# A change to a kernel

A Trainium2 kernel in raw Bass. Each change is traced through the code before it is run; then its result is given, and at the end why.

## The inputs

From the reference program:

~~~python
D_MODEL = 1024
BATCH = 1
SEQ = 512
DEPTH = 2
CHUNK = 64
Q_BLOCK = 128
EPS = 1e-6
ROPE_THETA = 10000.0
CONV_DIM = D_MODEL
CONV_W = 3
SSD_HEADS = 16
SSD_HEAD_DIM = 64
SSD_DIM = SSD_HEADS * SSD_HEAD_DIM
SSD_GROUPS = 2
SSD_STATE = 64
SSD_CONV_W = 4
SSD_CONV_DIM = SSD_DIM + 2 * SSD_GROUPS * SSD_STATE
IN_EVEN = 3 * CONV_DIM + SSD_DIM + SSD_CONV_DIM + SSD_HEADS
MIX_EVEN = CONV_DIM + SSD_DIM
DIFF_HEADS = 8
DIFF_HEAD_DIM = 64
D_FF = 2816
N_EXPERTS = 8
TOP_K = 2
MOE_BLOCK = 128
N_EVEN = (DEPTH + 1) // 2
N_ODD = DEPTH // 2
kernel_name = "hybrid_conv_ssd_diffattn_moe_trunk"
~~~

The reference program's inputs, by name, type and shape:

~~~text
x: float32 [1, 512, 1024]
even_norm_mix: float32 [1, 1024]
even_w_in: float32 [1, 1024, 5392]
even_conv_w: float32 [1, 3, 1024]
ssd_conv_w: float32 [1, 4, 1280]
ssd_conv_b: float32 [1, 1280]
ssd_dt_bias: float32 [1, 16]
ssd_a_log: float32 [1, 16]
ssd_d: float32 [1, 16]
ssd_norm_g: float32 [1, 1024]
even_w_out: float32 [1, 2048, 1024]
even_norm_ffn: float32 [1, 1024]
ffn_w_gate: float32 [1, 1024, 2816]
ffn_w_up: float32 [1, 1024, 2816]
ffn_w_down: float32 [1, 2816, 1024]
odd_norm_mix: float32 [1, 1024]
attn_w_qkv: float32 [1, 1024, 3072]
attn_q_norm: float32 [1, 64]
attn_k_norm: float32 [1, 64]
attn_lambda_q1: float32 [1, 64]
attn_lambda_k1: float32 [1, 64]
attn_lambda_q2: float32 [1, 64]
attn_lambda_k2: float32 [1, 64]
attn_sub_norm: float32 [1, 128]
attn_w_o: float32 [1, 1024, 1024]
odd_norm_ffn: float32 [1, 1024]
moe_w_router: float32 [1, 1024, 8]
moe_w_gate: float32 [1, 8, 1024, 2816]
moe_w_up: float32 [1, 8, 1024, 2816]
moe_w_down: float32 [1, 8, 2816, 1024]
~~~

## The kernel

This version passes the check below. Parts that the changes do not touch are left out, as marked.

~~~python
import math
import numpy as np
import concourse.bass as bass
from concourse import mybir
F32 = mybir.dt.float32
F32R = mybir.dt.float32r
I32 = mybir.dt.int32
U32 = mybir.dt.uint32
ALU = mybir.AluOpType
ACT = mybir.ActivationFunctionType
AX = mybir.AxisListType
P = 128
D = 1024
SEQ = 512
NT = SEQ // P
KD = D // P
# ... lines 17 to 19 left out
XBC_TILES = (D + 4 * SSD_N) // P
COL_CG, COL_HV, COL_Z, COL_XBC = D, 2 * D, 3 * D, 4 * D
COL_END = 4 * D + XBC_TILES * P + SSD_HEADS
# ... lines 23 to 27 left out
FF = 2816
FT = FF // P
HALF_FT = FT // 2
HALF_UNITS = (HALF_FT + 1) // 2
E = 8
CAP = 160
MAXPASS = (2 * SEQ + E * (CAP - 1)) // CAP
# ... lines 35 to 41 stand in the diff
UNIT = KD * P
U_XBC = 0
U_DT = U_XBC + XBC_TILES
U_Z = U_DT + 1
U_A = U_Z + 8
U_OUT = U_A + 3 * KD
U_FF = U_OUT + 16
# ... lines 49 to 53 left out
R_CONV, R_SCONV, R_SBIAS = 0, 3 * KD, 3 * KD + 4 * XBC_TILES
N_ROWS = R_SBIAS + XBC_TILES
def build_trunk(nc, t, y_dram, h_slots):
    base = (nc.sbuf_base + 63) // 64 * 64
    top = nc.sbuf_usable_end
    def place(name, shape, dtype, offset):
        n = int(np.prod(shape[1:])) * 4
        assert base + offset + n <= top, (name, base + offset + n - top)
        return nc.alloc_sbuf_tensor_at(name, shape, dtype, offset=base + offset), offset + n
    K4 = 4096
    x_sb, o = place("x_sb", [P, NT, D], F32, 0)
    act_a_hi, o = place("act_a_hi", [P, KD, SEQ], F32R, o)
    act_a_lo, o_b = place("act_a_lo", [P, KD, SEQ], F32R, o)
    act_b_hi, o = place("act_b_hi", [P, KD, SEQ], F32R, o_b)
    act_b_lo, o = place("act_b_lo", [P, KD, SEQ], F32R, o)
# ... lines 69 to 71 left out
    gain, o = place("gain", [P, D], F32, o)
    htmp, o = place("htmp", [P, D], F32, o)
    ident, o = place("ident", [P, P], F32, o)
    t_incl, o = place("t_incl", [P, P], F32, o)
    t_gt, o = place("t_gt", [P, P], F32, o)
    ones, o = place("ones", [P, P], F32, o)
# ... lines 78 to 81 left out
    xbcT, o = place("xbcT", [P, XBC_TILES, SEQ], F32, scratch)
    zs, o = place("zs", [P, NT, D], F32, o)
    xs, o = place("xs", [P, D], F32, o)
    b_tok, o = place("b_tok", [P, P], F32, o)
    xdt, o = place("xdt", [P, D], F32, o)
    xw, o = place("xw", [P, D], F32, o)
# ... lines 88 to 95 left out
    conv_acc, cg_sb = htmp[:, 0:SEQ], htmp[:, SEQ:2 * SEQ]
    o_xs = scratch + XBC_TILES * SEQ * 4 + NT * D * 4
    xbc_in, o2 = place("xbc_in", [P, 2, 516], F32, o_xs)
    xbc_acc, o2 = place("xbc_acc", [P, 2, SEQ], F32, o2)
    dt_rows, o2 = place("dt_rows", [P, SEQ], F32, o2)
    rows_sb, o2 = place("rows_sb", [P, P], F32, o2)
    htmp2, o2 = place("htmp2", [P, D], F32, scratch + XBC_TILES * SEQ * 4)
    normed = (htmp, htmp2)
    ff_hi, o = place("ff_hi", [P, HALF_FT, SEQ], F32R, scratch)
# ... lines 105 to 125 left out
    ps = nc.alloc_psum_tensor("ps", [P, 8, 512], F32)
# ... lines 127 to 129 left out
    def sem(name):
        sems[name] = nc.alloc_semaphore(name)
        return sems[name]
# ... lines 133 to 196 left out
    w_router, o = place("w_router", [P, KD, E], F32, scratch + 57344)
# ... lines 198 to 203 left out
    def load_expert_round(sp, e, r):
        wg, wu, wd = w_slots[r % WSLOTS]
        c = slice(2 * P * r, 2 * P * (r + 1))
        for dst, src in ((wg, t["moe_w_gate"][0][e, :, c]), (wu, t["moe_w_up"][0][e, :, c]),
                         (wd, t["moe_w_down"][0][e, c, :])):
            sp.dma_start(dst[:], src.rearrange("(k p) n -> p k n", p=P)).then_inc(w_in[r % WSLOTS], 16)
# ... lines 210 to 212 left out
    def _(sp):
        rows = [(t["even_conv_w"][0].rearrange("j (f p) -> (j f) p", p=P), R_CONV, 3 * KD),
                (t["ssd_conv_w"][0].rearrange("j (f p) -> (j f) p", p=P), R_SCONV, 4 * XBC_TILES),
                (t["ssd_conv_b"].rearrange("o (f p) -> (o f) p", p=P), R_SBIAS, XBC_TILES)]
        for tt in range(NT):
            sp.dma_start(x_sb[:, tt, :], t["x"][0, tt * P:(tt + 1) * P, :]).then_inc(x_in[tt], 16)
# ... lines 219 to 233 left out
        for u in range(N_UNITS):
# ... lines 235 to 248 left out
            if u == U_FF + 2 * FF_HALF - 6:
# ... lines 250 to 256 left out
                sp.dma_start(w_router[:], t["moe_w_router"][0].rearrange("(k p) e -> p k e", p=P)).then_inc(moe_in, 16)
# ... lines 258 to 262 left out
    def _(pe):
# ... lines 264 to 290 left out
        def of(hi, lo, k0=0):
            return lambda k, tt: (hi[:, k - k0, tt * P:(tt + 1) * P], lo[:, k - k0, tt * P:(tt + 1) * P])
        def turn(n, tt, source):
            pe.wait_ge(h_ready, NT * n + tt + 1)
            for half in range(2):
                i = 8 * n + 2 * tt + half
                bank = 4 + (2 * tt + half) % 4
                if 2 * tt + half >= 4:
                    pe.wait_ge(lo_ev, i - 3)
                for j in range(4):
                    c = (4 * half + j) * P
                    mm = pe.transpose(ps[:, bank, j * P:(j + 1) * P], source(tt)[:, c:c + P], ident[:])
                mm.then_inc(turned, 1)
# ... lines 304 to 307 left out
        def first_features(n, u0):
            turn(n, 0, normed_tile)
            turn(n, 1, normed_tile)
            for half in range(2):
                turned_parts(n, 2 * half + 1)
                cut = slice(256 * half, 256 * half + 256)
# ... lines 314 to 349 left out
        pe.transpose(ps[:, 5, 0:N_ROWS], rows_sb[0:N_ROWS, :], ident[0:N_ROWS, 0:N_ROWS]).then_inc(rows_turned, 1)
# ... lines 351 to 356 left out
        for tt in range(NT):
            mm = pe.transpose(ps[:, 5, tt * P:(tt + 1) * P], dt_rows[:, tt * P:(tt + 1) * P], ident[:])
        mm.then_inc(dt_turned, 1)
# ... lines 360 to 363 left out
        def ssd_first(c):
# ... lines 365 to 374 left out
            pe.transpose(ps[:, 5, 0:P], xbcT[:, KD, ts], ident[:]).then_inc(xs_turned, 1)
# ... lines 376 to 379 left out
            for g in range(2):
                r = slice(64 * g, 64 * g + 64)
                pe.drain()
                mm = pe.matmul(ps[:, 5, 192 + P * g:192 + P * g + P], xbcT[r, KD, ts], xbcT[r, KD + 1, ts],
                               start=True, stop=True)
            mm.then_inc(ssd_small, 1)
# ... lines 386 to 393 left out
        def ssd_second(c):
# ... lines 395 to 403 left out
            if c >= 1:
                for g in range(2):
                    r = slice(64 * g, 64 * g + 64)
                    mm = pe.matmul(ps[:, 6 + g, :], xbcT[r, KD + 1, ts], state[r, :], start=True, stop=True)
            if c < NT - 1:
                pe.wait_ge(es_ready, c + 1)
                for g in range(2):
                    r = slice(64 * g, 64 * g + 64)
                    mm = pe.matmul(ps[r, 5, :], b_tok[:, r], xw[:, 512 * g:512 * g + 512], start=True, stop=True)
            mm.then_inc(ssd_out, 1)
# ... lines 414 to 430 left out
        def turn_y(i, tile):
            if (i, tile) == (0, NT - 1):
                pe.wait_ge(y_evac, NT)
            if i in (1, 2) and tile in (1, 3):
                turn(1, 2 * i - 2 + tile // 2, lambda tt: zs[:, tt, :])
            if (i, tile) == (4, 0):
                turned_parts(1, NT - 1)
# ... lines 438 to 469 left out
        for i, source in enumerate((q_tok, k_tok)):
            for pair in range(PAIRS):
# ... lines 472 to 474 left out
                for tt in range(NT):
                    mm = pe.transpose(ps[:, n % 4, tt * P:(tt + 1) * P],
                                      source[:, tt, pair * P:(pair + 1) * P], ident[:])
                mm.then_inc(qk_turned, 1)
# ... lines 479 to 481 left out
        for n in range(N + 3):
            if n < N:
# ... lines 484 to 487 left out
                for m in range(2):
# ... lines 489 to 492 left out
                    mm = pe.matmul(ps[:, b, w - 64:w], att_small[r, 0:P], att_small[r, P:P + 64],
                                   start=False, stop=True, skip_group_check=True)
                mm.then_inc(scores_done, 1)
            if 2 <= n < N + 2:
# ... lines 497 to 500 left out
                for b in range(i + 1):
                    mm = pe.transpose(ps[:, 4 + n % 2, b * P:(b + 1) * P],
                                      diff[:, n % 2, b * P:(b + 1) * P], ident[:])
                mm.then_inc(diff_turned, 1)
            if n >= 3:
# ... lines 506 to 509 left out
                for b in range(i + 1):
                    mm = pe.matmul(ps[:, 6 + (n - 3) % 2, 0:P], diffT[:, (n - 3) % 2, b * P:(b + 1) * P],
                                   v_tok[:, b, pair * P:(pair + 1) * P], start=(b == 0), stop=(b == i))
                mm.then_inc(heads_out, 1)
# ... lines 514 to 517 left out
    def _(act):
        made = [0]
        def high_parts(upto):
            while made[0] <= min(upto, N_UNITS - 1):
# ... lines 522 to 525 left out
                act.activation(w_hi[:, u % HL_SLOTS, 0:size(u)], raw[:, u % RAW_SLOTS, 0:size(u)],
                               ACT.Copy).then_inc(hi_done, 1)
# ... lines 528 to 531 left out
        def root_mean_squares(k, tile_ready):
            for tt in range(NT):
# ... lines 534 to 538 left out
                act.activation(stat[:, 8 * k + 4 + tt:8 * k + 5 + tt], stat[:, 8 * k + tt:8 * k + tt + 1], ACT.Sqrt,
                               scale=1.0 / D, bias=stat[:, 60:61]).then_inc(rms_done, 1)
        def turned_high(n, hi, u0, scale=1.0):
            for tt in range(NT):
                if tt == 1:
                    high_parts(u0 + AHEAD)
                for half in range(2):
                    i = 8 * n + 2 * tt + half
                    act.wait_ge(turned, i + 1)
                    act.activation(hi[:, 4 * half:4 * half + 4, tt * P:(tt + 1) * P],
                                   ps[:, 4 + (2 * tt + half) % 4, :].rearrange("p (a b) -> p a b", a=4),
                                   ACT.Copy, scale=scale).then_inc(hi_ev, 1)
        def load_root_table():
            act.activation(stat[:, 62:63], stat[:, 60:61], ACT.Sqrt)
        squares = ps[:, 0:2, :].rearrange("p a b -> p (a b)")
# ... lines 554 to 558 left out
        for f in range(XBC_TILES + 1):
            if f < XBC_TILES:
# ... lines 561 to 563 left out
                act.activation(xbc_in[:, f % 2, 3:515], ps[:, f % 4, :], ACT.Copy).then_inc(xbc_evac, 1)
            if f >= 1:
                act.wait_ge(xbc_conv, f)
                act.activation(xbcT[:, f - 1, :], xbc_acc[:, (f - 1) % 2, :], ACT.Silu).then_inc(xbc_silu, 1)
        after(U_DT)
        act.activation(dt_rows[:], ps[:, 4, :], ACT.Copy).then_inc(dt_evac, 1)
        for g in range(2):
# ... lines 571 to 574 left out
            for tt in range(NT):
                act.activation(zs[:, tt, 512 * g:512 * g + 512], ps[:, 4 * g + tt, :], ACT.Silu).then_inc(z_evac, 1)
# ... lines 577 to 579 left out
        def ssd_first(c):
# ... lines 581 to 587 left out
            act.activation(b_tok[:], ps[:, 5, 0:P], ACT.Copy).then_inc(xs_evac, 1)
# ... lines 589 to 592 left out
            if c == 0:
                act.wait_ge(y_zeroed, 32 * ((y_dram.shape[0] + P - 1) // P))
# ... lines 595 to 606 left out
        for a in range(KD):
# ... lines 608 to 610 left out
            act.activation(cg_sb, ps[:, 0, :], ACT.Copy).then_inc(cg_evac, 1)
# ... lines 612 to 618 left out
            act.activation(act_b_hi[:, a, :], conv_acc, ACT.Copy).then_inc(ya_hi, 1)
# ... lines 620 to 622 left out
        act.activation(stat[:, 48:56], stat[:, 40:48], ACT.Sqrt, scale=2.0 / D,
                       bias=stat[:, 60:61]).then_inc(y_rms, 1)
# ... lines 625 to 633 left out
        for half in range(2):
            u0 = U_FF + half * FF_HALF
            for f in range(HALF_FT):
# ... lines 637 to 640 left out
                act.activation(ff_gate[:, n % 2, :], ps[:, 2 * (n % 2), :], ACT.Silu).then_inc(ff_silu, 1)
# ... lines 642 to 645 left out
                act.activation(ff_hi[:, f, :], ff_val[:, n % 2, :], ACT.Copy).then_inc(ff_hi_done, 1)
# ... lines 647 to 653 left out
        for g in range(6):
# ... lines 655 to 657 left out
            if g < 4:
                for tt in range(NT):
# ... lines 660 to 664 left out
                    act.activation(head_ss[:, 8:16], head_ss[:, 0:8], ACT.Sqrt, scale=1.0 / HD,
                                   bias=stat[:, 60:61]).then_inc(qk_root, 1)
            else:
                for tt in range(NT):
                    act.activation(v_tok[:, tt, 512 * (g - 4):512 * (g - 4) + 512], ps[:, 4 * (g % 2) + tt, :],
                                   ACT.Copy).then_inc(v_evac, 1)
        for n in range(16):
            act.wait_ge(qk_turned, n + 1)
            act.activation((qT, kT)[n // 8][:, n % 8, :], ps[:, n % 4, :], ACT.Copy).then_inc(qk_evac, 1)
        items = [(pair, i) for pair in range(PAIRS) for i in reversed(range(NT))]
        N = len(items)
        for n in range(N + 3):
            if n < N:
# ... lines 678 to 682 left out
                for m in range(2):
                    act.activation(probs[:, n % 2, m, 0:w], ps[:, 2 * (n % 2) + m, 0:w], ACT.Exp, scale=SCALE,
                                   bias=soft[:, n % 2, m:m + 1], accum_out=soft[:, n % 2, 2 + m:3 + m])
                    act.drain().then_inc(exp_done, 1)
            if 2 <= n < N + 2:
# ... lines 688 to 692 left out
                act.activation(diffT[:, n % 2, 0:w], ps[:, 4 + n % 2, 0:w], ACT.Copy).then_inc(diffT_ready, 1)
# ... lines 694 to 700 left out
        act.activation(head_ss[:, 32:64], head_ss[:, 0:32], ACT.Sqrt, scale=1.0 / P,
                       bias=stat[:, 60:61]).then_inc(o_rms, 1)
# ... lines 703 to 706 left out
    def _(pool):
# ... lines 708 to 742 left out
        def log_decays(c, h):
# ... lines 744 to 746 left out
            pool.tensor_tensor(dtri[:, h % 2], t_incl[:].unsqueeze(1).to_broadcast([P, 4, P]),
                               d.unsqueeze(2).to_broadcast([P, 4, P]), ALU.mult).then_inc(dtri_ready, 1)
# ... lines 749 to 764 left out
        pool.iota(iota_e, [[1, 8]], base=0, channel_multiplier=0, allow_small_or_imprecise_dtypes=True)
        pool.iota(iota_w, [[1, 16]], base=0, channel_multiplier=0, allow_small_or_imprecise_dtypes=True)
# ... lines 767 to 779 left out
    def _(dve):
# ... lines 781 to 795 left out
        def turned_low(n, tt, hi, lo, scale=1.0):
# ... lines 797 to 804 left out
        def add_to_x(g, last_unit, c0):
            dve.wait_ge(unit_used, last_unit + 1)
            for tt in range(NT):
                xx = x_sb[:, tt, c0:c0 + 512]
                dve.tensor_tensor(xx, ps[:, 4 * (g % 2) + tt, :], xx, ALU.add).then_inc(acc_evac, 1)
# ... lines 810 to 816 left out
        for f in range(XBC_TILES):
# ... lines 818 to 823 left out
            for j in range(1, 4):
                dve.drain()
                ins = dve.scalar_tensor_tensor(acc, src[:, j:j + 512], w[j], acc, ALU.mult, ALU.add)
            ins.then_inc(xbc_conv, 1)
# ... lines 828 to 872 left out
        def ssd_second(c):
# ... lines 874 to 883 left out
            if c < NT - 1:
                if c == 0:
                    dve.tensor_copy(state[:], ps[:, 5, :]).then_inc(state_ready, 1)
                else:
# ... lines 888 to 891 left out
                    dve.tensor_tensor(state[:], ps[:, 5, :], state[:], ALU.add).then_inc(state_ready, 1)
# ... lines 893 to 924 left out
        for c in range(NT):
            for g in range(2):
                z = zs[:, c, 512 * g:512 * g + 512]
                ins = dve.scalar_tensor_tensor(z, z, stat[:, 48 + 2 * c + g:49 + 2 * c + g],
                                               gain[:, 512 * g:512 * g + 512], ALU.mult, ALU.mult)
            ins.then_inc(h_ready, 1)
# ... lines 931 to 973 left out
        for g in range(4):
            dst, i = (q_tok, k_tok)[g // 2], g // 2
            for tt in range(NT):
                n = 4 * g + tt
                bank = ps[:, 4 * (g % 2) + tt, :].rearrange("p (h d) -> p h d", h=8)
# ... lines 979 to 982 left out
                dve.reduce_sum(head_ss[:, 0:8], sq_tmp[:].rearrange("p (h d) -> p h d", h=8),
                               AX.X).then_inc(qk_rms, 1)
# ... lines 985 to 987 left out
                dve.tensor_tensor(tmp[:, :, 32:64], bank[:, :, 0:32],
                                  s3[:, 32:64].unsqueeze(1).to_broadcast([P, 8, 32]), ALU.mult).then_inc(acc_evac, 1)
# ... lines 990 to 992 left out
                dve.reciprocal(head_ss[:, 16:24], head_ss[:, 8:16])
                dve.drain()
                dve.tensor_tensor(dst[:, tt, 512 * (g % 2):512 * (g % 2) + 512].rearrange("p (h d) -> p h d", h=8),
                                  tot, head_ss[:, 16:24].unsqueeze(2).to_broadcast([P, 8, HD]),
# ... lines 997 to 1001 left out
        for n in range(N + 3):
            if n < N:
# ... lines 1004 to 1007 left out
                for m in range(2):
                    dve.reduce_max(s2[:, 6 + m:7 + m], ps[:, 2 * (n % 2) + m, 0:w], AX.X)
# ... lines 1010 to 1016 left out
            if 1 <= n <= N:
# ... lines 1018 to 1022 left out
                dve.reciprocal(s2[:, 4:6], s2[:, 2:4])
# ... lines 1024 to 1029 left out
                dve.scalar_tensor_tensor(diff[:, b, 0:w], probs[:, b, 1, 0:w], s2[:, 5:6], diff[:, b, 0:w],
                                         ALU.mult, ALU.add).then_inc(diff_ready, 1)
        dve.tensor_scalar(small[:, 63:64], small[:, 63:64], 1.0 - LAMBDA_INIT, None, ALU.mult)
        dve.wait_ge(o_rms, 1)
        dve.reciprocal(head_ss[:, 32:64], head_ss[:, 32:64])
        dve.drain()
        for tt in range(NT):
            v = o_tok[:, tt, :].rearrange("p (h d) -> p h d", h=8)
            dve.tensor_tensor(v, v, head_ss[:, 32 + 8 * tt:40 + 8 * tt].unsqueeze(2).to_broadcast([P, 8, P]),
# ... lines 1039 to 1045 left out
    return dict(x_sb=x_sb, sem=sem, place=place, ps=ps, gain=gain, gain_in=gain_in, ident=ident, ones=ones,
                t_incl=t_incl, stat=stat, w_slots=w_slots, w_in=w_in, moe_in=moe_in, w_router=w_router,
                rt=rt, idx=idx, top_i=top_i, pass_t=pass_t, load_expert_round=load_expert_round)
def build_experts(nc, out, y_dram, h_slots, x_sb, sem, place, ps, gain, gain_in, ident, ones, t_incl, stat,
                  w_slots, w_in, moe_in, w_router, rt, idx, top_i, pass_t, load_expert_round):
    CAP2 = CAP - P
    o = 4 * NT * D * 4
    hT, _ = place("hT", [P, KD, SEQ], F32, o)
    xT, o = place("xT", [P, KD, CAP], F32, o)
# ... lines 1055 to 1060 stand in the diff
    y_rows, o = place("y_rows_sb", [P, D], F32, o)
# ... lines 1062 to 1068 stand in the diff
    chosen, onehot = cut(80, 8), cut(96, 64)
# ... lines 1070 to 1075 stand in the diff
    steps = cut(448, 128)
    slot_i, slot_y, npass_i = idx[:, 0:8], idx[:, 8:16], idx[:, 16:17]
    eps = stat[:, 60:61]
    rms, h_made = sem("moe_rms"), sem("h_made")
    h_turned, hT_made, routed = sem("h_turned"), sem("hT_made"), sem("routed")
    gate_diff, gate_exp, sel_made, ranked = sem("gate_diff"), sem("gate_exp"), sem("sel_made"), sem("ranked")
    slots_made, passes_made, scattered = sem("slots_made"), sem("passes_made"), sem("scattered")
    rows_got, pool_step = sem("rows_got"), sem("pool_step")
    x_turned, x_copied, xT_made = sem("x_turned"), sem("x_copied"), sem("xT_made")
    tile_done, silu_done, hid_made = sem("tile_done"), sem("silu_done"), sem("hid_made")
# ... lines 1086 to 1091 stand in the diff
    def last_use(s):
        return s + WSLOTS * (uses(s) - 1)
    def n_passes(eng):
        return eng.value_load(npass_i[0:1, :], min_val=E, max_val=MAXPASS)
    block = nc.Block()
# ... lines 1097 to 1105 stand in the diff
            with sp.If(w < n):
                e = sp.value_load(pass_t[0:1, 0, bass.ds(w, 1)], min_val=0, max_val=E - 1)
                for r in range(EARLY, ROUNDS):
                    s = r % WSLOTS
# ... lines 1110 to 1116 stand in the diff
                                     ).then_inc(rows_got, 16)
                    if r == 5:
                        sp.wait_ge(y_copied, w * 2 + 2)
                        sp.dma_start(y_dram[bass.ds(w * CAP, P), :], y_rows[:]).then_inc(y_stored, 16)
                        sp.dma_start(y_dram[bass.ds(w * CAP + P, CAP2), :], y_rows2[0:CAP2, :]).then_inc(y_stored, 16)
                    if r == 9:
                        sp.wait_ge(y_stored, w * 32 + 32)
                        sp.sem_inc(y_free, 1)
            with sp.If(w < n - 1):
                e = sp.value_load(pass_t[0:1, 0, bass.ds(w + 1, 1)], min_val=0, max_val=E - 1)
                for r in range(EARLY):
                    sp.wait_ge(down_done, w * ROUNDS + (ROUNDS + last_use(r) + 1))
                    load_expert_round(sp, e, r)
        sp.wait_ge(y_copied, 2 * n + 2)
        sp.dma_start(y_dram[bass.ds(n * CAP, P), :], y_rows[:]).then_inc(y_stored, 16)
        sp.dma_start(y_dram[bass.ds(n * CAP + P, CAP2), :], y_rows2[0:CAP2, :]).then_inc(y_stored, 16)
        for tt in range(NT):
            sp.wait_ge(out_made, tt + 1)
            sp.dma_start(out[0, tt * P:(tt + 1) * P, :], x_sb[:, tt, :]).then_inc(out_stored, 16)
        sp.wait_ge(out_stored, 16 * NT)
    @block.tensor
# ... lines 1138 to 1144 stand in the diff
                if 2 * tt + half >= 4:
                    pe.wait_ge(hT_made, 2 * tt + half - 3)
                for j in range(4):
                    c = (4 * half + j) * P
# ... lines 1149 to 1168 stand in the diff
            mm.then_inc(x_turned, 1)
        def turn_x_rest():
            for k in range(KD):
# ... lines 1172 to 1185 stand in the diff
            def hidden(f):
                s = (f // 2) % WSLOTS
                c = (f % 2) * P
                b = 3 + f % 3
                if f % 2 == 0:
                    pe.wait_ge(w_in[s], w * (48 * uses(s)) + 48 * (f // 2 // WSLOTS + 1))
                pe.wait_ge(hid_made, w * FT + (FT, FT - 2, FT - 1)[f] if f < 3 else w * FT + (FT + f - 2))
                for i in range(2):
                    for k in range(KD):
                        mm = pe.matmul(ps[:, b, i * CAP:i * CAP + width], w_slots[s][i][:, k, c:c + P],
                                       xT[:, k, 0:width], start=(k == 0), stop=(k == KD - 1))
                mm.then_inc(tile_done, 1)
            def down(r):
                pe.wait_ge(hid_made, w * FT + (FT + 2 * r + 2))
                for f in (2 * r, 2 * r + 1):
                    for d in range(KD):
                        mm = pe.matmul(ps[:, d // 3, (d % 3) * CAP:(d % 3) * CAP + width],
                                       w_slots[r % WSLOTS][2][:, f % 2, d * P:(d + 1) * P], hid[:, f, 0:width],
                                       start=(f == 0 and d % 3 == 0), stop=(f == FT - 1), skip_group_check=True)
                mm.then_inc(down_done, 1)
            pe.wait_ge(xT_made, w + 1)
            for r in range(ROUNDS):
                if r == 7:
                    pe.wait_ge(x_copied, w * 2 + 3)
                hidden(2 * r)
                hidden(2 * r + 1)
                if r == 1:
                    pe.wait_ge(acc_read, w + 1)
                    pe.wait_ge(x_copied, w * 2 + 2)
                    turn_y(0, P)
                if r == 2:
                    pe.wait_ge(y_copied, w * 2 + 1)
# ... lines 1218 to 1224 stand in the diff
                if r >= 1:
                    down(r - 1)
            down(ROUNDS - 1)
        with pe.Fori(0, MAXPASS) as w:
            with pe.If(w < n):
                kind = pe.value_load(pass_t[0:1, 1, bass.ds(w, 1)], min_val=0, max_val=len(WIDTHS) - 1)
                for i, width in enumerate(WIDTHS):
                    with pe.If(kind == i):
# ... lines 1233 to 1259 stand in the diff
                for f in range(FT):
                    act.wait_ge(tile_done, w * FT + f + 1)
                    act.wait_ge(hid_made, w * FT + (f + FT - 1))
                    act.activation(silu_g[:, f % 2, :], ps[:, 3 + f % 3, 0:CAP], ACT.Silu).then_inc(silu_done, 1)
                    if f == 4:
                        act.wait_ge(y_turned, w * 2 + 1)
                        act.wait_ge(y_free, w + 1)
                        copy_y(y_rows, P)
# ... lines 1268 to 1304 stand in the diff
            dve.max(tops[:, 8 * tt:8 * tt + 8], lg)
        dve.drain()
        for tt in range(NT):
            dve.max_index(top_i[:, tt, :], tops[:, 8 * tt:8 * tt + 8], logits[:, 8 * tt:8 * tt + 8])
        top3 = tops.rearrange("p (t k) -> p t k", t=NT)
        dve.tensor_tensor(gdiff[:, 0:4].unsqueeze(2), top3[:, :, 1:2], top3[:, :, 0:1], ALU.subtract
                          ).then_inc(gate_diff, 1)
        dve.drain()
# ... lines 1313 to 1318 stand in the diff
        dve.tensor_tensor(sel, onehot[:, 0:32], onehot[:, 32:64], ALU.add).then_inc(sel_made, 1)
# ... lines 1320 to 1331 stand in the diff
            dve.scalar_tensor_tensor(nb, cnt, float(CAP * k), nb, ALU.is_gt, ALU.add)
        dve.drain()
        dve.tensor_tensor_scan(end, ones8, nb, 0.0, ALU.mult, ALU.add)
        dve.drain()
        dve.tensor_tensor(first, end, nb, ALU.subtract)
        dve.drain()
        r3 = rank.rearrange("p (t e) -> p t e", t=NT)
        dve.scalar_tensor_tensor(r3, first.unsqueeze(1).to_broadcast([P, NT, E]), float(CAP), r3, ALU.mult, ALU.add)
        dve.drain()
        dve.tensor_tensor(work.rearrange("p (k j) -> p k j", k=2), onehot.rearrange("p (k j) -> p k j", k=2),
                          rank.unsqueeze(1).to_broadcast([P, 2, 32]), ALU.mult)
        dve.drain()
        dve.reduce_sum(slot_f, work.rearrange("p (j e) -> p j e", j=8), AX.X)
        dve.drain()
        dve.tensor_scalar(slot_i, slot_f, -1.0, None, ALU.add)
        dve.tensor_scalar(slot_y, slot_f, float(CAP - 1), None, ALU.add)
# ... lines 1348 to 1352 left out
        dve.scalar_tensor_tensor(held, first, float(CAP), cnt, ALU.mult, ALU.add)
        dve.drain()
        dve.reduce_sum(pass_e, steps.rearrange("p (e w) -> p w e", e=8), AX.X)
# ... lines 1356 to 1358 left out
        dve.tensor_scalar(pass_n, iota_w, -float(CAP), held[:, 0:1], ALU.mult, ALU.add)
        for e in range(E - 1):
            dve.drain()
            dve.scalar_tensor_tensor(pass_n, s3[:, e, :], step_held[:, e:e + 1], pass_n, ALU.mult, ALU.add)
        dve.drain()
        dve.tensor_scalar(pass_k, pass_n, float(WIDTHS[0]), None, ALU.is_gt)
        for width in WIDTHS[1:-1]:
            dve.drain()
# ... lines 1367 to 1373 stand in the diff
        n = n_passes(dve)
        def copy_x_main():
            for h in range(2):
                ins = dve.tensor_copy(xT_next[:, 4 * h:4 * h + 4, 0:P], ps[:, 6 + h, :].rearrange("p (a b) -> p a b", a=4))
            ins.then_inc(x_copied, 1)
# ... lines 1379 to 1390 stand in the diff
                    dve.wait_ge(silu_done, w * FT + f + 1)
                    dve.tensor_tensor(hid[:, f, :], ps[:, 3 + f % 3, CAP:2 * CAP], silu_g[:, f % 2, :],
                                      ALU.mult).then_inc(hid_made, 1)
                    if f == 12:
                        dve.wait_ge(x_turned, w * 2 + 3)
                        copy_x_main()
                    if f == 16:
                        dve.wait_ge(x_turned, w * 2 + 4)
                        copy_x_rest()
                dve.drain()
                dve.tensor_copy(xT[:], xT_next[:]).then_inc(xT_made, 1)
                dve.wait_ge(down_done, w * ROUNDS + 2 * ROUNDS)
                for b in range(3):
                    m = min(3, KD - 3 * b)
# ... lines 1405 to 1418 stand in the diff
          "odd_norm_mix", "attn_w_qkv", "attn_q_norm", "attn_k_norm", "attn_lambda_q1", "attn_lambda_k1",
          "attn_lambda_q2", "attn_lambda_k2", "attn_sub_norm", "attn_w_o", "odd_norm_ffn",
          "moe_w_router", "moe_w_gate", "moe_w_up", "moe_w_down"]
def build(nc, t, out):
    y_dram = nc.dram_tensor("y_rows", ((MAXPASS + 1) * CAP, D), F32, kind="Internal").ap()
    h_slots = nc.dram_tensor("h_slots", ((MAXPASS + 1) * CAP, D), F32, kind="Internal").ap()
    build_experts(nc, out, y_dram, h_slots, **build_trunk(nc, t, y_dram, h_slots))
def rope_table():
    inv = (1.0 / (10000.0 ** (np.arange(0, HD, 2, dtype=np.float32) / HD))).astype(np.float32)
    ang = np.arange(SEQ, dtype=np.float32)[:, None] * inv[None, :]
    return np.stack([np.cos(ang), np.sin(ang)], axis=1).astype(np.float32)
def kernel(**inputs):
# ... lines 1431 to 1439 left out
    t["rope"] = nc.dram_tensor("in_rope", (SEQ, 2, HD // 2), F32, kind="ExternalInput").ap()
    out = nc.dram_tensor("out_x", (1, SEQ, D), F32, kind="ExternalOutput").ap()
    build(nc, t, out)
    return run_bass_kernel_spmd(nc, [arrays], core_ids=[0]).results[0]["out_x"]
~~~

## The check

Each version is built for the chip and then run in the instruction-level simulator with its race detector on. The run must end, and the outputs must be finite and agree with the reference within bounds. A version can fail by a data race, a semaphore race, a deadlock, NaN or inf, wrong values, a read of memory that it has not written, or a refusal by the build. The simulator fills memory that was never written with NaN and refuses most reads of bytes that still belong to an earlier tile. The race detector takes semaphore waits and drains, with what follows from them, as order. Queue order serves between TensorE's matmuls and transposes, except in the row-tile case below; on another engine it does not order a compute instruction's write after an earlier compute instruction's read, whatever the distance. It also counts as data races, when nothing orders them, two engines on one PSUM bank and 32-partition quadrant, reads included; two matmuls from different row tiles of one tiling mode into one bank and quadrant; and two Pool instructions in which different Q7 cores both read or both write the same 16 partitions, the cores being counted from each operand's start partition. A wait on an engine's compute instruction covers its earlier compute instructions. Most reads of SBUF or PSUM bytes last written under another tensor's name are refused, padding included.

## Change 1, to the kernel above

~~~diff
--- before.py
+++ after.py
@@ -35,7 +35,7 @@
 ROUNDS = FT // 2
 WSLOTS = 4
 EARLY = WSLOTS - 1
-WIDTHS = (112, 128, 136, 144, CAP)
+WIDTHS = (128, 132, 138, 144, 152, CAP)
 RAW_SLOTS = 4
 HL_SLOTS = 4
 AHEAD = 3
@@ -1055,6 +1055,8 @@
     xT_next, o = place("xT_next", [P, KD, CAP], F32, o)
     hid, o = place("hid", [P, FT, CAP], F32, o)
     silu_g, o = place("silu_g", [P, 2, CAP], F32, o)
+    place_no, _ = place("place_no", [P, CAP], F32, o)
+    pick, _ = place("pick", [P, NT, CAP], F32, o + 4 * CAP)
     yT, o = place("yT", [P, KD, CAP], F32, o)
     x_rows, o = place("x_rows", [P, D], F32, o)
     x_rows2, o = place("x_rows2", [P, D], F32, o)
@@ -1062,7 +1064,8 @@
     y_rows2, o = place("y_rows2_sb", [P, D], F32, o)
     h_tok, o = place("h_tok", [P, NT, D], F32, o)
     assert o <= 8 * NT * D * 4
-    y_got, _ = place("y_got", [P, 2 * NT, D], F32, NT * D * 4)
+    y_lower = h_tok
+    y_higher, _ = place("y_higher", [P, NT, D], F32, NT * D * 4)
     def cut(lo, n):
         return rt[:, lo:lo + n]
     ss, logits, tops = cut(0, 16), cut(16, 32), cut(48, 32)
@@ -1070,6 +1073,7 @@
     sel, rank, cnt = cut(160, 32), cut(192, 32), cut(224, 8)
     nb, end, first = cut(232, 8), cut(240, 8), cut(248, 8)
     slot_f, gate, iota_e, iota_w, ones8 = cut(256, 8), cut(264, 8), cut(272, 8), cut(280, 16), cut(296, 8)
+    swap, keep, top_g, mine = cut(576, 4), cut(580, 4), cut(584, 8), cut(592, 4)
     held, step_held = cut(304, 8), cut(312, 8)
     work, gdiff = cut(320, 64), cut(384, 12)
     pass_e, pass_n, pass_k = cut(400, 16), cut(416, 16), cut(432, 16)
@@ -1086,6 +1090,7 @@
     down_done, acc_read = sem("down_done"), sem("acc_read")
     y_turned, y_copied, y_stored, y_free = sem("y_turned"), sem("y_copied"), sem("y_stored"), sem("y_free")
     y_back = [sem(f"y_back{i}") for i in range(2 * NT)]
+    hid_clear, places_ready, pick_made, picked = sem("hid_clear"), sem("places_ready"), sem("pick_made"), sem("picked")
     out_made, out_stored = sem("out_made"), sem("out_stored")
     def uses(s):
         return (ROUNDS - s + WSLOTS - 1) // WSLOTS
@@ -1097,9 +1102,6 @@
     block.__enter__()
     @block.sync
     def _(sp):
-        sp.wait_ge(scattered, 16 * 2 * NT)
-        sp.dma_start(x_rows[:], h_slots[0:P, :]).then_inc(rows_got, 16)
-        sp.dma_start(x_rows2[0:CAP2, :], h_slots[P:CAP, :]).then_inc(rows_got, 16)
         sp.wait_ge(passes_made, 1)
         n = n_passes(sp)
         with sp.Fori(0, MAXPASS) as w:
@@ -1110,7 +1112,8 @@
                     free = r - WSLOTS + 1 + ROUNDS if r >= WSLOTS else last_use(s) + 1
                     sp.wait_ge(down_done, w * ROUNDS + free)
                     load_expert_round(sp, e, r)
-                    if r == EARLY:
+                    if r == EARLY + 1:
+                        sp.wait_ge(scattered, 16 * 2 * NT)
                         sp.wait_ge(x_turned, w * 2 + 2)
                         sp.dma_start(x_rows[:], h_slots[bass.ds(w * CAP + CAP, P), :]).then_inc(rows_got, 16)
                         sp.dma_start(x_rows2[0:CAP2, :], h_slots[bass.ds(w * CAP + CAP + P, CAP2), :]
@@ -1138,7 +1141,7 @@
     def _(pe):
         pe.sem_inc(down_done, ROUNDS)
         pe.sem_inc(y_free, 1)
-        for tt in range(NT):
+        def turn_h(tt):
             pe.wait_ge(h_made, tt + 1)
             for half in range(2):
                 b = (2 * tt + half) % 4
@@ -1149,20 +1152,30 @@
                     mm = pe.transpose(ps[:, b, j * P:(j + 1) * P], h_tok[:, tt, c:c + P], ident[:])
                 mm.then_inc(h_turned, 1)
         pe.wait_ge(moe_in, 16)
-        for tt in range(NT):
-            pe.wait_ge(hT_made, 2 * tt + 2)
-            for k in range(KD):
-                mm = pe.matmul(ps[:, 4, 8 * tt:8 * tt + 8], hT[:, k, tt * P:(tt + 1) * P], w_router[:, k, :],
-                               start=(k == 0), stop=(k == KD - 1))
+        for tt in range(NT + 1):
+            if tt < NT:
+                turn_h(tt)
+            if tt >= 1:
+                pe.wait_ge(hT_made, 2 * tt)
+                for k in range(KD):
+                    mm = pe.matmul(ps[:, 6, 8 * tt - 8:8 * tt], hT[:, k, (tt - 1) * P:tt * P], w_router[:, k, :],
+                                   start=(k == 0), stop=(k == KD - 1))
         mm.then_inc(routed, 1)
         pe.wait_ge(sel_made, 1)
-        for tt in range(NT):
-            for u in range(tt + 1):
-                pe.matmul(ps[:, 5, 8 * tt:8 * tt + 8], (t_incl if u == tt else ones)[:], sel[:, 8 * u:8 * u + 8],
-                          start=(u == 0), stop=(u == tt))
-        for u in range(NT):
-            mm = pe.matmul(ps[:, 5, 32:40], ones[:], sel[:, 8 * u:8 * u + 8], start=(u == 0), stop=(u == NT - 1))
+        pe.matmul(ps[:, 7, 64:96], ones[:], sel, start=True, stop=True)
+        pe.matmul(ps[:, 7, 0:32], t_incl[:], sel, start=True, stop=False, skip_group_check=True)
+        for u in range(1, NT):
+            mm = pe.matmul(ps[:, 7, 8 * u:32], ones[:], sel[:, 0:32 - 8 * u], start=False, stop=(u == NT - 1),
+                           skip_group_check=True)
         mm.then_inc(ranked, 1)
+        pe.wait_ge(pick_made, 1)
+        for k in range(KD):
+            for tt in range(NT):
+                mm = pe.matmul(ps[:, k // 3, (k % 3) * CAP:(k % 3 + 1) * CAP], h_tok[:, tt, k * P:(k + 1) * P],
+                               pick[:, tt, :], start=(k % 3 == 0 and tt == 0), stop=(tt == NT - 1),
+                               skip_group_check=True)
+        mm.then_inc(picked, 1)
+        pe.sem_inc(x_turned, 2)
         def turn_x_main():
             for k in range(KD):
                 mm = pe.transpose(ps[:, 6 + k // 4, (k % 4) * P:(k % 4 + 1) * P], x_rows[:, k * P:(k + 1) * P], ident[:])
@@ -1172,14 +1185,10 @@
                 mm = pe.transpose(ps[:, 6, k * CAP2:(k + 1) * CAP2], x_rows2[0:CAP2, k * P:(k + 1) * P],
                                   ident[0:CAP2, 0:CAP2])
             mm.then_inc(x_turned, 1)
-        def turn_y(lo, n):
+        def turn_y(lo, n, bank=6):
             for k in range(KD):
-                mm = pe.transpose(ps[0:n, 6 + k // 4, (k % 4) * P:(k % 4 + 1) * P], yT[:, k, lo:lo + n], ident[:])
+                mm = pe.transpose(ps[0:n, bank + k // 4, (k % 4) * P:(k % 4 + 1) * P], yT[:, k, lo:lo + n], ident[:])
             mm.then_inc(y_turned, 1)
-        pe.wait_ge(rows_got, 32)
-        turn_x_main()
-        pe.wait_ge(x_copied, 1)
-        turn_x_rest()
         pe.wait_ge(passes_made, 1)
         n = n_passes(pe)
         def one_pass(w, width):
@@ -1218,7 +1227,7 @@
                     turn_y(P, CAP2)
                 if r == 5:
                     pe.wait_ge(y_copied, w * 2 + 2)
-                    pe.wait_ge(rows_got, w * 32 + 64)
+                    pe.wait_ge(rows_got, w * 32 + 32)
                     turn_x_main()
                 if r == 7:
                     turn_x_rest()
@@ -1233,27 +1242,27 @@
                         one_pass(w, width)
         pe.wait_ge(acc_read, n + 1)
         turn_y(0, P)
-        pe.wait_ge(y_copied, 2 * n + 1)
-        turn_y(P, CAP2)
+        turn_y(P, CAP2, 3)
     @block.scalar
     def _(act):
-        squares = ps[:, 6:8, :].rearrange("p a b -> p (a b)")
+        squares = ps[:, 4:6, :].rearrange("p a b -> p (a b)")
         for tt in range(NT):
             act.drain()
             act.activation(squares, x_sb[:, tt, :], ACT.Square, accum_out=ss[:, tt:tt + 1])
-        act.drain()
-        act.activation(ss[:, 4:8], ss[:, 0:4], ACT.Sqrt, scale=1.0 / D, bias=eps).then_inc(rms, 1)
+            act.drain()
+            act.activation(ss[:, 4 + tt:5 + tt], ss[:, tt:tt + 1], ACT.Sqrt, scale=1.0 / D, bias=eps).then_inc(rms, 1)
         for i in range(2 * NT):
             act.wait_ge(h_turned, i + 1)
             act.activation(hT[:, 4 * (i % 2):4 * (i % 2) + 4, (i // 2) * P:(i // 2 + 1) * P],
                            ps[:, i % 4, :].rearrange("p (a b) -> p a b", a=4), ACT.Copy).then_inc(hT_made, 1)
         act.wait_ge(gate_diff, 1)
         act.activation(gdiff[:, 4:8], gdiff[:, 0:4], ACT.Exp).then_inc(gate_exp, 1)
+        act.activation(ss[:, 8:12], gdiff[:, 0:4], ACT.Silu)
         act.wait_ge(passes_made, 1)
         n = n_passes(act)
-        def copy_y(dst, rows):
+        def copy_y(dst, rows, bank=6):
             for h in range(2):
-                ins = act.activation(dst[0:rows, 512 * h:512 * h + 512], ps[0:rows, 6 + h, :], ACT.Copy)
+                ins = act.activation(dst[0:rows, 512 * h:512 * h + 512], ps[0:rows, bank + h, :], ACT.Copy)
             ins.then_inc(y_copied, 1)
         with act.Fori(0, MAXPASS) as w:
             with act.If(w < n):
@@ -1268,37 +1277,51 @@
                     if f == 6:
                         act.wait_ge(y_turned, w * 2 + 2)
                         copy_y(y_rows2, CAP2)
+        act.activation(ss[:, 8:12], ss[:, 0:4], ACT.Copy)
         act.wait_ge(y_turned, 2 * n + 1)
         act.wait_ge(y_free, n + 1)
         copy_y(y_rows, P)
         act.wait_ge(y_turned, 2 * n + 2)
-        copy_y(y_rows2, CAP2)
+        copy_y(y_rows2, CAP2, 3)
     @block.gpsimd
     def _(pool):
+        pool.iota(place_no[:], [[1, CAP]], base=1, channel_multiplier=0, allow_small_or_imprecise_dtypes=True)
+        pool.drain().then_inc(places_ready, 1)
         pool.wait_ge(slots_made, 1)
         for j in range(2 * NT):
             pool.indirect_dma_start(h_slots, bass.IndirectOffsetOnAxis(ap=slot_i[:, j:j + 1], axis=0),
                                     h_tok[:, j % NT, :], None).then_inc(scattered, 16)
         pool.wait_ge(passes_made, 1)
         n = n_passes(pool)
+        def gather(dst, k):
+            for tt in range(NT):
+                j = NT * k + tt
+                pool.indirect_dma_start(dst[:, tt, :], None, y_dram,
+                                        bass.IndirectOffsetOnAxis(ap=slot_y[:, j:j + 1], axis=0)
+                                        ).then_inc(y_back[j], 16)
+        pool.wait_ge(y_stored, 32 * n)
+        pool.sem_inc(pool_step, 1)
+        gather(y_lower, 0)
         pool.wait_ge(y_stored, 32 * n + 32)
         pool.sem_inc(pool_step, 1)
-        for j in range(2 * NT):
-            pool.indirect_dma_start(y_got[:, j, :], None, y_dram,
-                                    bass.IndirectOffsetOnAxis(ap=slot_y[:, j:j + 1], axis=0)).then_inc(y_back[j], 16)
+        gather(y_higher, 1)
     @block.vector
     def _(dve):
-        dve.memset(yT[:], 0.0)
         dve.memset(ones8, 1.0)
-        dve.wait_ge(rms, 1)
-        dve.reciprocal(ss[:, 4:8], ss[:, 4:8])
-        dve.drain()
         dve.wait_ge(gain_in, 80)
         for tt in range(NT):
+            dve.wait_ge(rms, tt + 1)
+            dve.reciprocal(ss[:, 4 + tt:5 + tt], ss[:, 4 + tt:5 + tt])
+            dve.drain()
             dve.scalar_tensor_tensor(h_tok[:, tt, :], x_sb[:, tt, :], ss[:, 4 + tt:5 + tt], gain[:],
                                      ALU.mult, ALU.mult).then_inc(h_made, 1)
+        dve.memset(yT[:], 0.0)
+        dve.wait_ge(rms, NT)
+        dve.memset(ps[:, 4:6, 0:2 * CAP], 0.0)
+        dve.wait_ge(hT_made, 2 * NT)
+        dve.memset(ps[:, 3, 0:2 * CAP], 0.0)
         dve.wait_ge(routed, 1)
-        dve.tensor_copy(logits, ps[:, 4, 0:32])
+        dve.tensor_copy(logits, ps[:, 6, 0:32])
         dve.drain()
         for tt in range(NT):
             lg = logits[:, 8 * tt:8 * tt + 8]
@@ -1313,6 +1336,14 @@
         for k in range(2):
             dve.tensor_copy(chosen[:, 4 * k:4 * k + 4].unsqueeze(2), top_i[:, :, k:k + 1])
         dve.drain()
+        dve.tensor_tensor(swap, chosen[:, 0:4], chosen[:, 4:8], ALU.is_gt)
+        dve.tensor_tensor(keep, chosen[:, 4:8], chosen[:, 0:4], ALU.is_gt)
+        dve.tensor_tensor(mine, chosen[:, 0:4], chosen[:, 4:8], ALU.min)
+        dve.drain()
+        dve.tensor_tensor(chosen[:, 4:8], chosen[:, 0:4], chosen[:, 4:8], ALU.max)
+        dve.drain()
+        dve.tensor_copy(chosen[:, 0:4], mine)
+        dve.drain()
         dve.tensor_tensor(onehot.rearrange("p (j e) -> p j e", j=8), iota_e.unsqueeze(1).to_broadcast([P, 8, 8]),
                           chosen.unsqueeze(2).to_broadcast([P, 8, 8]), ALU.is_equal)
         dve.drain()
@@ -1320,12 +1351,27 @@
         dve.wait_ge(gate_exp, 1)
         dve.tensor_scalar(gdiff[:, 8:12], gdiff[:, 4:8], 1.0, None, ALU.add)
         dve.drain()
-        dve.reciprocal(gate[:, 0:4], gdiff[:, 8:12])
-        dve.drain()
-        dve.tensor_tensor(gate[:, 4:8], gate[:, 0:4], gdiff[:, 4:8], ALU.mult)
+        dve.reciprocal(top_g[:, 0:4], gdiff[:, 8:12])
+        dve.drain()
+        dve.tensor_tensor(top_g[:, 4:8], top_g[:, 0:4], gdiff[:, 4:8], ALU.mult)
+        dve.drain()
+        for k in range(2):
+            for g, flags in ((top_g[:, 0:4], (keep, swap)[k]), (top_g[:, 4:8], (swap, keep)[k])):
+                part = work[:, 8 * k:8 * k + 4] if flags is keep else work[:, 8 * k + 4:8 * k + 8]
+                dve.tensor_tensor(part, g, flags, ALU.mult)
+        dve.drain()
+        for k in range(2):
+            dve.tensor_tensor(gate[:, 4 * k:4 * k + 4], work[:, 8 * k:8 * k + 4], work[:, 8 * k + 4:8 * k + 8], ALU.add)
         dve.wait_ge(ranked, 1)
-        dve.tensor_copy(rank, ps[:, 5, 0:32])
-        dve.tensor_copy(cnt, ps[:, 5, 32:40])
+        dve.wait_ge(places_ready, 1)
+        dve.tensor_tensor(mine.unsqueeze(2), ps[:, 7, 0:32].rearrange("p (t e) -> p t e", t=NT)[:, :, 0:1],
+                          sel.rearrange("p (t e) -> p t e", t=NT)[:, :, 0:1], ALU.mult)
+        dve.drain()
+        for tt in range(NT):
+            ins = dve.tensor_scalar(pick[:, tt, :], place_no[:], mine[:, tt:tt + 1], None, ALU.is_equal)
+        ins.then_inc(pick_made, 1)
+        dve.tensor_copy(rank, ps[:, 7, 0:32])
+        dve.reduce_sum(cnt, ps[:, 7, 64:96].rearrange("p (t e) -> p e t", t=NT), AX.X)
         dve.memset(nb, 1.0)
         for k in range(1, (SEQ + CAP - 1) // CAP):
             dve.drain()
@@ -1367,7 +1413,6 @@
             dve.scalar_tensor_tensor(pass_k, pass_n, float(width), pass_k, ALU.is_gt, ALU.add)
         dve.drain()
         dve.tensor_copy(pass_t[:, 1, :], pass_k)
-        dve.memset(ps[:, 0:6, :], 0.0)
         dve.drain().then_inc(acc_read, 1)
         dve.drain().then_inc(passes_made, 1)
         dve.sem_inc(hid_made, FT)
@@ -1379,12 +1424,12 @@
         def copy_x_rest():
             dve.tensor_copy(xT_next[:, :, P:CAP], ps[:, 6, 0:KD * CAP2].rearrange("p (a b) -> p a b", a=KD)
                             ).then_inc(x_copied, 1)
-        dve.wait_ge(x_turned, 1)
-        copy_x_main()
-        dve.wait_ge(x_turned, 2)
-        copy_x_rest()
-        dve.drain()
-        dve.tensor_copy(xT[:], xT_next[:]).then_inc(xT_made, 1)
+        dve.wait_ge(picked, 1)
+        for b in range(3):
+            m = min(3, KD - 3 * b)
+            dve.tensor_copy(xT[:, 3 * b:3 * b + m, :], ps[:, b, 0:m * CAP].rearrange("p (a b) -> p a b", a=m))
+        dve.drain().then_inc(xT_made, 1)
+        dve.sem_inc(x_copied, 2)
         with dve.Fori(0, MAXPASS) as w:
             with dve.If(w < n):
                 for f in range(FT):
@@ -1405,14 +1450,16 @@
                     dve.tensor_copy(yT[:, 3 * b:3 * b + m, :],
                                     ps[:, b, 0:m * CAP].rearrange("p (a b) -> p a b", a=m))
                 dve.drain().then_inc(acc_read, 1)
-        for tt in range(NT):
-            for k in range(2):
+        for k, got in enumerate((y_lower, y_higher)):
+            for tt in range(NT):
                 j = NT * k + tt
                 dve.wait_ge(y_back[j], 16)
-                dve.drain()
-                ins = dve.scalar_tensor_tensor(x_sb[:, tt, :], y_got[:, j, :], gate[:, j:j + 1], x_sb[:, tt, :],
+                if tt == 0:
+                    dve.drain()
+                ins = dve.scalar_tensor_tensor(x_sb[:, tt, :], got[:, tt, :], gate[:, j:j + 1], x_sb[:, tt, :],
                                                ALU.mult, ALU.add)
-            ins.then_inc(out_made, 1)
+                if k:
+                    ins.then_inc(out_made, 1)
     block.__exit__(None, None, None)
 INPUTS = ["x", "even_norm_mix", "even_w_in", "even_conv_w", "ssd_conv_w", "ssd_conv_b", "ssd_dt_bias", "ssd_a_log",
           "ssd_d", "ssd_norm_g", "even_w_out", "even_norm_ffn", "ffn_w_gate", "ffn_w_up", "ffn_w_down",
~~~

### Trace

1. The diff in order.
   - `WIDTHS` becomes (128, 132, 138, 144, 152, CAP).
   - New `place_no` [P,160] and `pick` [P,4,160] are placed at `yT`'s offset.
   - `y_got` is split into `y_lower = h_tok` and `y_higher`. New `rt` cuts are 576:596, and there are four new semaphores.
   - SP: the first row loads go; the row load moves to r == EARLY+1 behind `scattered`.
   - PE: `turn_h` is interleaved with routing in bank 6, ranking moves to bank 7, a pick matmul uses banks 0-2, `sem_inc(x_turned, 2)` is added, and `turn_y` takes a bank.
   - ACT: squares go to banks 4-5 with a root per tile; table-load activations are added; the last copy reads banks 3-4.
   - Pool: `iota` into `place_no`; two gathers.
   - DVE: `memset(yT)` moves after the norms; PSUM memsets for banks 3-5; expert choices sorted; `pick` made; `xT` from banks 0-2; final sums by half.

2. Widths. `pass_k` starts with `> 128` and adds one for each of `WIDTHS[1:-1]`, that is 132, 138, 144, 152. The top index is 5, equal to `len(WIDTHS) - 1`. A pass of 160 rows gives 5, so the width is CAP. This closes.

3. Bytes of the new tensors. Let o be the end of `silu_g`. `place_no` takes 160*4 = 640 bytes, o to o+640. `pick` begins at o+640 and takes 4*160*4 = 2560 bytes, to o+3200. Both calls discard the returned end (`place_no, _`, `pick, _`), so `yT, o = place("yT", [P, KD, CAP], F32, o)` begins at the same o and takes 8*160*4 = 5120 bytes. All of `place_no` and `pick` lies within `yT`. No growth, so space is not at issue. The sharing needs an order among the writers, taken up in steps 8 and 9.

4. Routing and ranking in PSUM. ACT squares sit in banks 4-5 while `turn_h` uses banks 0-3 and routing bank 6, so engines do not meet there. DVE clears banks 4-5 after `dve.wait_ge(rms, NT)`, which follows the last square, and bank 3 after `hT_made` reaches 8, ACT's last read of it. In bank 7 the totals go to columns 64:96, then `ps[:, 7, 0:32]` with `start=True` clears the bank's bits but not the data, as the Trainium skill's PSUM page states. The u = 1..3 matmuls then add `sel[:, 0:32-8u]` at columns 8u:32, whose bits are set. For tile 3 this sums tiles 0, 1, 2 with `ones` and tile 3 with `t_incl`. Right.

5. Pick logic. The first pass is expert 0's, since `nb` starts at 1.0. `mine` is rank times selection for expert 0, one-based, and `place_no` is meant to hold 1..160 (`base=1`). Equality would give a one-hot column per token. Per bank the accumulation starts only at `k % 3 == 0 and tt == 0`, so the other columns overwrite once and then add. Banks 0-2 were last read by ACT, and DVE's wait for `hT_made` 8 comes before `pick_made`. DVE reads them after `picked`, and PE's first pass waits `xT_made`. This holds if `place_no` holds its values.

6. Semaphores of the passes. `x_turned` gets 2 by PE, so pass 0 waits 2 on SP and 3 and 4 on DVE, as before. `x_copied` gets 2 by DVE, after which PE waits 2 and then 3. `rows_got` starts at 0 now, and pass w waits 32w+32; pass 0 loads 32. Does the first load outrun the scatter? `sp.wait_ge(scattered, 128)` precedes it. These counts agree.

7. The two gathers. With sorted experts the lower one is at most expert 6, and expert 7 always has a pass, so the last pass never holds a lower row. The loop has stored passes up to n-2 when `y_stored` is 32n, and the final stores are issued only after the r == 9 wait for 32n. `h_tok` is free by then: SP had waited for the scatter and the pick matmuls precede the passes. `y_higher` waits 32n+32. No fault.

8. Writers of `place_no`. On Pool the block opens with `pool.iota(place_no[:], ...)` then `pool.drain().then_inc(places_ready, 1)`; nothing is waited for first. On DVE, the order is `memset(ones8)`, `wait_ge(gain_in, 80)`, four trips with `wait_ge(rms, 1..4)`, then `dve.memset(yT[:], 0.0)`. Is the memset ordered after the iota? DVE's `dve.wait_ge(places_ready, 1)` stands much later, after `wait_ge(ranked, 1)`. `rms` comes from ACT, whose printed stream up to there waits on nothing from Pool in this block. `gain_in` is a DMA count; no printed line ties it to this iota. So bytes o..o+640 are written by Pool and by DVE with no semaphore between them. The architecture page of the Trainium skill says engines run in parallel and order only through semaphores. Two unordered writes from different engines to the same bytes are a data race on every schedule.

9. What follows if the iota lands first, as it likely does: the memset covers `place_no` with zeros under the name `yT`, and `dve.tensor_scalar(pick[:, tt, :], place_no[:], ...)` reads bytes last written as `yT`, a read the check refuses. Later `pick` leaves o+640..o+3200 under its own name, while pass 0's `turn_y(0, P)` reads `yT` before DVE has written it again, since the first copy to `yT` ends pass 0. Both reads come after the memset.

10. Remaining places. `turn_y(P, CAP2, 3)` uses banks 3-4, last read by DVE and ACT in the last pass, before `acc_read` n+1. The extra ACT writes touch only `ss[:, 8:12]`.

11. Weighing. The unordered writes of `place_no` and `yT` are met first, at the memset, and do not depend on timing. The refused read of step 9 follows after it. The forecast is a data race between Pool's iota and DVE's memset.

Verdict before the run: it fails with a data race (chance of passing: 4 in 100).

### Result

The version failed with a data race.

~~~text
RaceCondition: Single-core race (core 0)
WRITE(yT_8865) without proper synchronization with prior op WRITE(place_no_8863) which is Pool instruction #231, but this WRITE is only synchronized with Pool instructions through #230.
Prior Instruction I-13732 :  PL Iota out=[dt.float32@place_no_8863_set:[[160, 128], [1, 160]]] pattern=[[1, 160]] base=1 channel_multiplier=0 
Current Instruction I-13821 : DVE Memset out=[dt.float32@yT_8865_set:[[1280, 128], [1, 1280]]] mode=Const constant=0 
~~~

## Trying a fix

Step 8 found this: Pool instruction #231 is the `place_no` iota, and DVE's `yT` memset was synchronized only through #230. Clearing after `wait_ge(picked, 1)` orders it behind `places_ready` and every `pick` read, and leaves `yT` written last.

~~~diff
--- before.py
+++ after.py
@@ -1316,5 +1316,4 @@
             dve.scalar_tensor_tensor(h_tok[:, tt, :], x_sb[:, tt, :], ss[:, 4 + tt:5 + tt], gain[:],
                                      ALU.mult, ALU.mult).then_inc(h_made, 1)
-        dve.memset(yT[:], 0.0)
         dve.wait_ge(rms, NT)
         dve.memset(ps[:, 4:6, 0:2 * CAP], 0.0)
@@ -1426,4 +1425,5 @@
                             ).then_inc(x_copied, 1)
         dve.wait_ge(picked, 1)
+        dve.memset(yT[:], 0.0)
         for b in range(3):
             m = min(3, KD - 3 * b)
~~~

DVE has by then waited for `places_ready`, and `picked` follows PE's wait for `pick_made`, so every use of the shared bytes is over. The drain that raises `xT_made` covers the memset before pass 0's `turn_y`. No count or space changes. What remains is a fault the early stop hid, most likely the early gather of `y_lower` beside the final stores into `y_dram`, if that read is taken as the whole tensor. Chance of passing: 80 in 100.

The patched version passed the check.

The run reported no race or refused read in the simulator; the patched version was not run on a chip. The early gather of `y_lower` beside the final stores, named above as the likeliest remaining fault, was not reported. The patch cures the fault and adds no semaphore. It gives up clearing `yT` while routing still runs: the memset now stands between `picked` and `xT_made`. The bytes of `x_rows`, first loaded behind a `down_done` wait that follows pass 0's `down(0)`, are another place for the two tensors, not run. Neither hunk was tested alone.

## Why change 1 failed

The Trainium skill's architecture page gives the rule: engines run in parallel and order only through semaphores. Before the change, no other tensor printed for this block lay on `yT`'s bytes, so its early memset needed no wait on Pool.

A chip would be harmed (not run): if the memset lands last, `place_no` is zero, and `ALU.is_equal` then marks every token whose `mine` is 0 in all 160 columns.

The trace in hindsight. The forecast was right. Steps 3 and 8 decided it: step 3 gave the overlap with correct bytes, and step 8 named the two writers and the late `places_ready` wait. The refused read of step 9 was not reached in the failing version. In the patched version the tensors still share bytes, but the memset comes after the last use of `place_no` and `pick`, so it does not arise.

To carry over. When a change places a new tensor over an existing one, list the writes and reads of both, initial memsets included. For each pair of accesses, one to each tensor, with at least one write, find what orders it; between engines that is a semaphore wait, with what follows from it. For this check, see also that each read meets bytes last written under its own tensor's name.
